# A change to a kernel

A Trainium2 kernel in Tile for eight cores. Each change is traced through the code before it is run; then its result is given, and at the end why.

## The inputs

From the reference program:

~~~python
D_MODEL = 1024
BATCH = 1
SEQ = 256
DEPTH = 2
ATT_HEADS = 8
ATT_KV_HEADS = 2
HEAD_DIM = 64
WINDOW = 128
ATT_BLOCK = 128
ATT_WIDTH = ATT_HEADS * HEAD_DIM
KV_WIDTH = ATT_KV_HEADS * HEAD_DIM
CONV_WIDTH = 512
CONV_K = 3
POOL_SIZES = (2, 4, 8, 16)
POOL_GROUP = 128
POOL_WIDTH = 512
SGU_GROUPS = 4
SGU_CHUNK = 128
SGU_WIDTH = 512
SGU_GROUP = SGU_WIDTH // SGU_GROUPS
N_BRANCH = 4
BRANCH_WIDTH = 512
IN_COLS = ATT_WIDTH + 2 * KV_WIDTH + 3 * CONV_WIDTH + POOL_WIDTH + 2 * SGU_WIDTH + N_BRANCH * D_MODEL
FFN_HIDDEN = 2816
N_EXPERTS = 8
TOP_K = 2
N_DENSE = (DEPTH + 1) // 2
N_MOE = DEPTH // 2
RMS_EPS = 1e-6
NEG_INF = -1e30
kernel_name = "hybrid_gated_multimixer_moe_trunk"
_drawn_inputs = setup_float32
def setup_float32(seed: int = 0) -> dict:
    key = jax.random.key(0)
    ks = jax.random.split(key, 24)
    nrm = lambda k, shape, scale: jax.random.normal(k, shape, jnp.float32) * scale
    gain = lambda k, shape: 1.0 + 0.05 * jax.random.normal(k, shape, jnp.float32)
    return {
        "x": nrm(ks[0], (BATCH, SEQ, D_MODEL), 1.0),
        "ln_mix_g": gain(ks[1], (DEPTH, D_MODEL)),
        "w_in": nrm(ks[2], (DEPTH, D_MODEL, IN_COLS), D_MODEL ** -0.5),
        "attn_sinks": nrm(ks[3], (DEPTH, ATT_HEADS), 1.0),
        "conv_w": nrm(ks[4], (DEPTH, CONV_K, CONV_WIDTH), CONV_K ** -0.5),
        "pool_w": nrm(ks[5], (DEPTH, len(POOL_SIZES), POOL_GROUP, POOL_GROUP), POOL_GROUP ** -0.5),
        "pool_scale": gain(ks[6], (DEPTH, POOL_WIDTH)),
        "sgu_w": nrm(ks[7], (DEPTH, SGU_GROUPS, SGU_CHUNK, SGU_CHUNK), SGU_CHUNK ** -0.5),
        "sgu_b": gain(ks[8], (DEPTH, SGU_GROUPS, SGU_CHUNK)),
        "w_branch": nrm(ks[9], (DEPTH, N_BRANCH, BRANCH_WIDTH, D_MODEL), BRANCH_WIDTH ** -0.5),
        "w_out": nrm(ks[10], (DEPTH, D_MODEL, D_MODEL), D_MODEL ** -0.5),
        "ln_ffn_g": gain(ks[11], (DEPTH, D_MODEL)),
        "dense_w_gate": nrm(ks[12], (N_DENSE, D_MODEL, FFN_HIDDEN), D_MODEL ** -0.5),
        "dense_w_up": nrm(ks[13], (N_DENSE, D_MODEL, FFN_HIDDEN), D_MODEL ** -0.5),
        "dense_w_down": nrm(ks[14], (N_DENSE, FFN_HIDDEN, D_MODEL), FFN_HIDDEN ** -0.5),
        "router_w": nrm(ks[15], (N_MOE, D_MODEL, N_EXPERTS), D_MODEL ** -0.5),
        "router_b": nrm(ks[16], (N_MOE, N_EXPERTS), 0.01),
        "moe_w_gate": nrm(ks[17], (N_MOE, N_EXPERTS, D_MODEL, FFN_HIDDEN), D_MODEL ** -0.5),
        "moe_w_up": nrm(ks[18], (N_MOE, N_EXPERTS, D_MODEL, FFN_HIDDEN), D_MODEL ** -0.5),
        "moe_w_down": nrm(ks[19], (N_MOE, N_EXPERTS, FFN_HIDDEN, D_MODEL), FFN_HIDDEN ** -0.5),
        "ln_final_g": gain(ks[20], (D_MODEL,)),
    }
def setup_float32(seed=0):
    import zlib
    import numpy as np
    out = dict(_drawn_inputs(seed))
    spreads = {}
    factors = {'attn_sinks': 2.871, 'router_b': 6.418}
    for name, (base, spread) in spreads.items():
        noise = np.random.default_rng([zlib.crc32(name.encode()), seed]).standard_normal(out[name].shape)
        drawn = base * np.exp(spread * noise) if base else spread * noise
        out[name] = __import__('jax').numpy.asarray(drawn.astype(out[name].dtype))
    for name, factor in factors.items():
        out[name] = (out[name] * factor).astype(out[name].dtype)
    return out
def setup_inputs():
    return {k: jnp.asarray(v).astype(jnp.bfloat16) for k, v in setup_float32(0).items()}
~~~

## The kernel

This version passes the check below.

~~~python
import ml_dtypes
import numpy as np
import concourse.bass as bass
from concourse import mybir
F32 = mybir.dt.float32
BF = mybir.dt.bfloat16
ALU = mybir.AluOpType
ACTF = mybir.ActivationFunctionType
AX = mybir.AxisListType
D = 1024
S = 256
IN_COLS = 7936
COL_Q, COL_K, COL_V, COL_C, COL_P, COL_U, COL_SV, COL_G = 0, 512, 640, 768, 2304, 2816, 3328, 3840
FH = 352
EH = 2816
NHT = 22
CAP = 96
EPS = 1e-6
ALL = ("core_a", "core_b", "hbm")
PAIR = ("core_a", "core_b")
def input_shard_spec():
    return {
        "attn_sinks": (None, ALL),
        "conv_w": (None, None, ALL),
        "pool_w": (None, PAIR, None, "hbm"),
        "pool_scale": (None, ALL),
        "sgu_w": (None, PAIR, None, None),
        "sgu_b": (None, PAIR, None),
        "w_branch": (None, "hbm", None, PAIR),
        "w_out": (None, None, ALL),
        "ln_ffn_g": (None, ALL),
        "dense_w_gate": (None, None, ALL),
        "dense_w_up": (None, None, ALL),
        "dense_w_down": (None, ALL, None),
        "moe_w_gate": (None, ALL, None, None),
        "moe_w_up": (None, ALL, None, None),
        "moe_w_down": (None, ALL, None, None),
    }
def _tables():
    p = np.arange(128)[:, None]
    f = np.arange(128)[None, :]
    ident = (p == f).astype(np.float32)
    neg = -1e30
    m_prev = np.where(f > p, 0.0, neg)
    m_cur = np.where(f <= p, 0.0, neg)
    amask = np.concatenate([m_cur, m_prev, m_cur], axis=1)
    upper = (p <= f).astype(np.float32)
    strict = (p < f).astype(np.float32)
    tab = np.concatenate([ident, amask, upper, strict], axis=1)
    bands = []
    t = np.arange(256)[None, :]
    s = np.arange(256)[:, None]
    for w in (2, 4, 8, 16):
        cnt = np.minimum(t + 1, w)
        m = ((s <= t) & (s > t - w)) / cnt - (s == t)
        bands.append(np.concatenate([m[:128, :128], m[:128, 128:], m[128:, 128:]], axis=1))
    bands = np.concatenate(bands, axis=1)
    f32 = np.broadcast_to(np.arange(256)[None, :], (128, 256))
    sel = np.concatenate([np.broadcast_to(np.eye(8)[e][None, :], (128, 8)) for e in range(8)], axis=1)
    return (tab.astype(ml_dtypes.bfloat16), bands.astype(ml_dtypes.bfloat16),
            np.ascontiguousarray(f32, dtype=np.float32), np.ascontiguousarray(sel, dtype=np.float32))
def kernel(tc, ins, outs):
    nc = tc.nc
    out = outs[0]
    pe, dve, act, pool_e, sp = nc.tensor, nc.vector, nc.scalar, nc.gpsimd, nc.sync
    pid = sp.partition_id()
    tab_np, bands_np, f32_np, sel_np = _tables()
    tab_d = nc.inline_tensor(tab_np, name="tab_c")
    bands_d = nc.inline_tensor(bands_np, name="bands_c")
    f32_d = nc.inline_tensor(f32_np, name="f32_c")
    sel_d = nc.inline_tensor(sel_np, name="sel_c")
    import contextlib
    es = contextlib.ExitStack()
    ET = mybir.EngineType
    with es:
        cst = es.enter_context(tc.sbuf_pool(name="cst", bufs=1))
        exch = es.enter_context(tc.sbuf_pool(name="exch", bufs=1))
        wts = es.enter_context(tc.sbuf_pool(name="wts", bufs=1))
        wk = es.enter_context(tc.sbuf_pool(name="wk", bufs=1))
        wk2 = es.enter_context(tc.sbuf_pool(name="wk2", bufs=2))
        ps = es.enter_context(tc.psum_pool(name="ps", bufs=1))
        cnt = [0]
        def T(pool, shape, dt=BF, name=None, tag=None, **kw):
            cnt[0] += 1
            nm = f"{name}_{cnt[0]}"
            return pool.tile(shape, dt, name=nm, tag=tag or nm, **kw)
        def mm(dt=F32, shape=None):
            return T(ps, shape or [128, 512], dt, name="mm", tag="mm", bufs=4)
        def sm(dt=F32, shape=None):
            return T(ps, shape or [128, 512], dt, name="sm", tag="sm", bufs=2)
        r_br = T(exch, [128, 8, 256], name="r_br")
        r_mg = T(exch, [128, 2, 8, 256], name="r_mg")
        r_x = T(exch, [128, 8, 256], name="r_x")
        r_st = T(exch, [128, 8, 2], F32, name="r_st")
        r_a2a = T(exch, [128, 8, 256], name="r_a2a")
        r_y = r_mg[:].rearrange("p i r f -> p (i r f)")[:, 0:1024].rearrange("p (r f) -> p r f", r=8)
        r_f = r_br[:]
        AG = dict(repeat="R p f -> S p R f")
        A2A = dict(rearrange="R p S f -> S p R f")
        NSEM = 18
        cc = es.enter_context(tc.collective(replica_groups=[list(range(8))],
                                            shared_outs=[r_br[:], r_mg[:], r_x[:], r_st[:], r_a2a[:]], sems=NSEM))
        nsem = [0]
        es.enter_context(tc.manual_schedule(engines={ET.PE, ET.DVE, ET.Activation, ET.Pool, ET.SP}))
        def send(dst, src, kind):
            sem = cc.sems[nsem[0]]
            nsem[0] += 1
            n = cc.remote_dma_broadcast_einops(dst, src, remote_sem=sem, **kind)
            return sem, n, dst
        def land(tok):
            cc.wait_inc(tok[0], tok[1], acquire=[tok[2]])
        SYNC = mybir.DependencyInfo(mybir.DependencyClass.Sync, mybir.DependencyReason.DATA)
        def load(out_, in_, gate=None):
            i = sp.dma_start(out=out_, in_=in_)
            if gate is not None:
                tc.add_manual_dep(i.ins, gate.ins.name, SYNC, reason="load order")
        def mul(out_, a, b):
            return dve.tensor_tensor(out=out_, in0=a, in1=b, op=ALU.mult)
        XT = 45056 + 19 * 4096
        xin = T(wts, [128, 2, D], name="xin", offset=XT + 4096)
        for b in range(2):
            load(xin[:, b], ins["x"][0, b * 128:b * 128 + 128])
        tab = T(cst, [128, 768], name="tab")
        ident, amask, upper, strict = tab[:, 0:128], tab[:, 128:512], tab[:, 512:640], tab[:, 640:768]
        act.dma_start(out=tab[:], in_=tab_d[:, :])
        gmix = T(cst, [128, 8], name="gmix")
        act.dma_start(out=gmix[:], in_=ins["ln_mix_g"][0].rearrange("(k p) -> p k", p=128),
                      allow_slow_non_contiguous=True)
        ones = T(cst, [128, 128], name="ones")
        dve.memset(ones[:], 1.0)
        onesf = T(cst, [128, 128], F32, name="onesf")
        dve.memset(onesf[:], 1.0)
        identf = T(cst, [128, 128], F32, name="identf")
        W_FFN = 24 * 1024 + 512
        WGU = 22 * 2048
        class MixW:
            pass
        def proj_tiles(w):
            w.w1 = T(wts, [128, 8, 384], name="w1", offset=0)
            w.w2 = T(wts, [128, 8, 256], name="w2", offset=6144)
        def rest_tiles(w):
            w.w3 = T(wts, [128, 8, 2, 256], name="w3", offset=10240)
            w.wb = T(wts, [128, 8, 256], name="wb", offset=18432)
            w.wo = T(wts, [128, 8, 128], name="wo", offset=22528)
        queue = []
        def feed(n, gate=None):
            for _ in range(n):
                queue.pop(0)(gate)
        def load_proj(w, l):
            src = ins["w_in"][l].rearrange("(k p) c -> p k c", p=128)
            def cols(dst, off, n):
                queue.append(lambda gate: load(dst, src[:, :, bass.ds(off, n)], gate))
            cols(w.w1[:, :, 0:64], pid * 64 + COL_Q, 64)
            cols(w.w1[:, :, 128:192], (pid // 4) * 64 + COL_K, 64)
            cols(w.w1[:, :, 64:128], pid * 64 + COL_C, 64)
            cols(w.w1[:, :, 192:256], pid * 64 + (COL_C + 512), 64)
            cols(w.w2[:, :, 0:64], (pid // 4) * 64 + COL_V, 64)
            cols(w.w2[:, :, 64:192], (pid // 2) * 128 + COL_P, 128)
            cols(w.w2[:, :, 192:256], pid * 64 + COL_SV, 64)
            cols(w.w1[:, :, 320:384], pid * 64 + (COL_C + 1024), 64)
            cols(w.w1[:, :, 256:320], pid * 64 + COL_U, 64)
        def load_gates(w, l, j, gate=None):
            src = ins["w_in"][l].rearrange("(k p) c -> p k c", p=128)
            load(w.w3[:, :, j, :],
                 src[:, :, bass.ds((pid % 2) * 2048 + (pid // 2) * 256 + (COL_G + j * 1024), 256)], gate)
        def load_branch(w, l, j, gate=None):
            load(w.wb[64 * j:64 * j + 64], ins["w_branch"][l, j].rearrange("(r p) c -> p r c", p=64), gate)
        def load_out(w, l, gate=None):
            load(w.wo[:], ins["w_out"][l].rearrange("(k p) c -> p k c", p=128), gate)
        mw0 = MixW()
        proj_tiles(mw0)
        rest_tiles(mw0)
        load_proj(mw0, 0)
        feed(9)
        load_gates(mw0, 0, 0)
        load_gates(mw0, 0, 1)
        load_branch(mw0, 0, 0)
        load_branch(mw0, 0, 1)
        load_out(mw0, 0)
        ppid = pool_e.partition_id()
        snk = T(cst, [128, 2], name="snk")
        pool_e.dma_start(out=snk[:], in_=ins["attn_sinks"].rearrange("l h -> h l").broadcast_to([128, 2]),
                         allow_slow_non_contiguous=True)
        convw = T(cst, [128, 2, 3], name="convw")
        pool_e.dma_start(out=convw[64:128], in_=ins["conv_w"].rearrange("l j c -> c l j"),
                         allow_slow_non_contiguous=True)
        sgw = T(cst, [128, 2, 128], name="sgw")
        pool_e.dma_start(out=sgw[:], in_=ins["sgu_w"].rearrange("l g t s -> t (l g) s"))
        sgb = T(cst, [1, 2, 128], name="sgb")
        pool_e.dma_start(out=sgb[:], in_=ins["sgu_b"].rearrange("l g t -> g l t"))
        bands = T(cst, [128, 384], name="bands")
        pool_e.dma_start(out=bands[:], in_=bands_d[:, bass.ds((ppid // 2) * 384, 384)])
        plw = T(cst, [128, 2, 64], name="plw")
        pool_e.dma_start(out=plw[:], in_=ins["pool_w"].rearrange("l g c d -> c (l g) d"))
        pls = T(cst, [64, 2], name="pls")
        pool_e.dma_start(out=pls[:], in_=ins["pool_scale"].rearrange("l c -> c l"), allow_slow_non_contiguous=True)
        xown = T(cst, [128, 2, 128], name="xown")
        gow = T(cst, [128, 4], name="gow")
        sel = T(cst, [128, 8], F32, name="sel")
        rw = T(cst, [128, 8, 8], name="rw")
        rb = T(cst, [128, 8], name="rb")
        gfin = T(cst, [128, 128], name="gfin")
        iota = T(cst, [128, 256], F32, name="iota")
        def late_params(gate):
            load(xown[:], ins["x"][0].rearrange("(b p) d -> p b d", p=128)[:, :, bass.ds(pid * 128, 128)], gate)
            sp.dma_start(out=gow[:, 0:2], in_=ins["ln_ffn_g"].rearrange("l p -> p l"), allow_slow_non_contiguous=True)
            sp.dma_start(out=gow[:, 2:3], in_=ins["ln_mix_g"][1:2].rearrange("l p -> p l")[bass.ds(pid * 128, 128)],
                         allow_slow_non_contiguous=True)
        def router_params(gate):
            load(sel[:], sel_d[:, bass.ds(pid * 8, 8)], gate)
            load(rw[:], ins["router_w"][0].rearrange("(k p) e -> p k e", p=128), gate)
            load(rb[:], ins["router_b"].broadcast_to([128, 8]), gate)
            load(gfin[:], ins["ln_final_g"][None, :][:, bass.ds(pid * 128, 128)].broadcast_to([128, 128]), gate)
            load(iota[:], f32_d[:, :], gate)
        late_params(None)
        negid = T(cst, [128, 128], name="negid")
        iotm = T(cst, [128, 256], F32, name="iotm")
        mhalf = T(cst, [128, 2], F32, name="mhalf")
        pool_e.memset(mhalf[:], -0.5)
        zpad = T(cst, [128, 258], name="zpad")
        pool_e.memset(zpad[:], 0.0)
        scrap = T(ps, [128, 512], F32, name="scrap", tag="scrap")
        def warm(n, after=None):
            for _ in range(n):
                pe.matmul(scrap[:], lhsT=ident, rhs=tab[:, 128:640], start=True, stop=True)
        gmixf = T(cst, [128, 8], F32, name="gmixf")
        dve.tensor_copy(gmixf[:], gmix[:])
        dve.tensor_copy(identf[:], ident)
        ssq = T(cst, [128, 2], F32, name="ssq")
        x0g = T(wts, [128, 8, 256], name="x0g", offset=XT + 8192)
        for b in range(2):
            junk = T(wts, [128, D], name="junk", offset=XT + b * 2048)
            act.activation(junk[:], xin[:, b], ACTF.Square, accum_out=ssq[:, b:b + 1])
        for k in range(0, 8, 2):
            tp = mm(BF, [128, 1024])
            for kk in range(2):
                for b in range(2):
                    pe.transpose(tp[:, kk * 256 + b * 128:kk * 256 + b * 128 + 128],
                                 xin[:, b, (k + kk) * 128:(k + kk + 1) * 128], ident)
            for kk in range(2):
                if kk:
                    act.activation(x0g[:, k + kk], tp[:, kk * 256:kk * 256 + 256], ACTF.Copy,
                                   scale=gmixf[:, k + kk:k + kk + 1])
                else:
                    dve.tensor_scalar(out=x0g[:, k + kk], in0=tp[:, kk * 256:kk * 256 + 256],
                                      scalar1=gmixf[:, k + kk:k + kk + 1], scalar2=None, op0=ALU.mult)
        def make_rstd(ssq_ap, out_=None):
            r = out_ if out_ is not None else T(wk2, [128, 2], F32, name="rstd", tag="rstd")
            dve.tensor_scalar(out=r[:], in0=ssq_ap, scalar1=1.0 / D, scalar2=EPS, op0=ALU.mult, op1=ALU.add)
            pool_e.tensor_tensor(out=r[:], in0=r[:], in1=mhalf[:], op=ALU.pow)
            return r
        def make_rbc(r):
            p = sm()
            for b in range(2):
                dgr = T(wk2, [128, 128], F32, name="dgr", tag="dgr")
                dve.tensor_scalar(out=dgr[:], in0=identf, scalar1=r[:, b:b + 1], scalar2=None, op0=ALU.mult)
                pe.matmul(p[:, b * 128:b * 128 + 128], lhsT=onesf, rhs=dgr[:], start=True, stop=True)
            bc = T(wk2, [128, 256], F32, name="rbc", tag="rbc")
            act.copy(bc[:], p[:, 0:256])
            return bc
        def ssq_landed():
            s_ = T(wk2, [128, 2], F32, name="ssx", tag="ssx")
            dve.tensor_reduce(out=s_[:], in_=r_st[:].rearrange("p r b -> p b r"), axis=AX.X, op=ALU.add)
            return s_
        xres = T(cst, [128, 256], F32, name="xres")
        xresg = T(cst, [128, 256], F32, name="xresg")
        gowf = T(cst, [128, 4], F32, name="gowf")
        hgow = T(cst, [128, 4], F32, name="hgow")
        snkn = T(cst, [128, 2], F32, name="snkn")
        snkf = T(cst, [128, 2], F32, name="snkf")
        plsf = T(cst, [64, 2], F32, name="plsf")
        rbf = T(cst, [128, 8], F32, name="rbf")
        cvf = T(cst, [128, 2, 3], F32, name="cvf")
        diag = []
        wsT = []
        def softmax_consts():
            dve.tensor_copy(snkf[:], snk[:])
            dve.tensor_scalar(out=snkn[:], in0=snk[:], scalar1=-1.0, scalar2=None, op0=ALU.mult)
            dve.tensor_copy(cvf[64:128], convw[64:128])
            for l in range(2):
                dg = T(cst, [128, 3, 64], name="cdiag")
                for j in range(3):
                    pool_e.tensor_scalar(out=dg[64:128, j], in0=tab[64:128, 64:128], scalar1=cvf[64:128, l, j:j + 1],
                                         scalar2=None, op0=ALU.mult)
                diag.append(dg)
        def sgu_consts():
            tp_ = sm(BF, [128, 1024])
            for l in range(2):
                pe.transpose(tp_[:, l * 128:128 + l * 128], sgw[:, l], ident)
            for l in range(2):
                w = T(cst, [128, 128], name="wsT")
                mul(w[:], tp_[:, l * 128:128 + l * 128], upper)
                wsT.append(w)
            dve.tensor_copy(plsf[:], pls[:])
        def residual_consts():
            tp_ = sm(BF, [128, 1024])
            for b in range(2):
                pe.transpose(tp_[:, b * 128:b * 128 + 128], xown[:, b], ident)
            dve.tensor_copy(gowf[:, 0:3], gow[:, 0:3])
            dve.tensor_scalar(out=hgow[:, 0:3], in0=gow[:, 0:3], scalar1=0.5, scalar2=None, op0=ALU.mult)
            dve.tensor_copy(xres[:], tp_[:, 0:256])
            dve.tensor_scalar(out=xresg[:], in0=xres[:], scalar1=gowf[:, 0:1], scalar2=None, op0=ALU.mult)
        def router_consts():
            dve.tensor_copy(rbf[:], rb[:])
            dve.tensor_scalar(out=negid[:], in0=ident, scalar1=-1024.0, scalar2=None, op0=ALU.mult)
            dve.tensor_scalar(out=iotm[:], in0=iota[:], scalar1=-1024.0, scalar2=None, op0=ALU.add)
        def send_stats(sqsrc):
            sq = T(wk, [128, 256], name="sq", tag="sq")
            act.activation(sq[:], sqsrc, ACTF.Square)
            p = sm()
            for b in range(2):
                pe.matmul(p[:, b:b + 1], lhsT=sq[:, b * 128:b * 128 + 128], rhs=ones[:, 0:1], start=True, stop=True)
            st = T(wk, [128, 2], F32, name="st", tag="st")
            gate = dve.tensor_copy(st[:], p[:, 0:2])
            return send(r_st[:], st[:], AG), gate
        def mixer(l, xg, tok, w, first_consts, loads):
            def proj(i):
                p = mm()
                for k in range(8):
                    pe.matmul(p[:, 0:256], lhsT=w.w1[:, k, i * 128:i * 128 + 128], rhs=xg[:, k, :],
                              start=(k == 0), stop=(k == 7))
                return p
            def vproj(b):
                p = mm()
                for k in range(8):
                    pe.matmul(p[:, 0:256], lhsT=xg[:, k, b * 128:b * 128 + 128], rhs=w.w2[:, k, :],
                              start=(k == 0), stop=(k == 7))
                return p
            if tok is None:
                rstd = make_rstd(ssq[:])
                warm(8)
                rbc = make_rbc(rstd)
                softmax_consts()
                p1 = proj(0)
                p2 = proj(1)
            else:
                land(tok[0])
                land(tok[1])
                rstd = make_rstd(ssq_landed()[:])
                p1 = proj(0)
                p2 = proj(1)
                rbc = make_rbc(rstd)
            t1 = T(wk, [128, 256], name="t1", tag="t31")
            t2 = T(wk, [128, 256], name="t2", tag="t32")
            t3 = T(wk, [128, 256], name="t3", tag="t33")
            vps = T(wk, [128, 2, 256], name="vps", tag="vps")
            ybr = T(wk, [128, 4, 2, 256], name="ybr", tag="ybr")
            th = T(wk, [128, 2, 2, 256], name="th", tag="ys")
            gall = T(wk, [128, 2, 2, 256], F32, name="gall", tag="hn")
            mall = T(wk, [128, 2, 2, 256], F32, name="mall", tag="pwT")
            def gates(j):
                p = mm()
                for i in range(2):
                    for k in range(8):
                        pe.matmul(p[:, i * 256:i * 256 + 256], lhsT=w.w3[:, k, j, i * 128:i * 128 + 128],
                                  rhs=xg[:, k, :], start=(k == 0), stop=(k == 7))
                g = gall[:, j]
                for i in range(2):
                    mul(g[:, i], p[:, i * 256:i * 256 + 256], rbc[:])
                act.activation(th[:, j], g, ACTF.Tanh, scale=0.5)
            mul(t1[:], p1[:, 0:256], rbc[:])
            mul(t2[:], p2[:, 0:256], rbc[:])
            pv0 = vproj(0)
            sc = sm()
            pe.matmul(sc[:, 0:384], lhsT=ident, rhs=amask, start=True, stop=False)
            pe.matmul(sc[:, 0:128], lhsT=t1[0:64, 0:128], rhs=t2[0:64, 0:128], start=False, stop=False)
            pe.matmul(sc[:, 128:384], lhsT=t1[0:64, 128:256], rhs=t2[0:64, 0:256], start=False, stop=True)
            act.activation(vps[:, 0], pv0[:, 0:256], ACTF.Copy, scale=rstd[:, 0:1])
            mx = T(wk2, [128, 2], F32, name="mx", tag="mx")
            dve.reduce_max(out=mx[:, 0:1], in_=sc[:, 0:128], axis=AX.X)
            dve.reduce_max(out=mx[:, 1:2], in_=sc[:, 128:384], axis=AX.X)
            nm = T(wk2, [128, 2], F32, name="nm", tag="nm")
            dve.tensor_scalar(out=nm[:], in0=mx[:], scalar1=-0.125, scalar2=snkn[:, l:l + 1], op0=ALU.mult, op1=ALU.min)
            pr = T(wk, [128, 384], name="pr", tag="pr")
            sums = T(wk2, [128, 2], F32, name="sums", tag="sums")
            se = T(wk2, [128, 2], F32, name="se", tag="se")
            act.activation(pr[:, 0:128], sc[:, 0:128], ACTF.Exp, bias=nm[:, 0:1], scale=0.125, accum_out=sums[:, 0:1])
            act.activation(pr[:, 128:384], sc[:, 128:384], ACTF.Exp, bias=nm[:, 1:2], scale=0.125,
                           accum_out=sums[:, 1:2])
            act.activation(se[:], nm[:], ACTF.Exp, bias=snkf[:, l:l + 1], scale=1.0)
            if tok is None:
                sgu_consts()
            p3 = proj(2)
            mul(t3[:], p3[:, 0:256], rbc[:])
            pool_e.tensor_tensor(out=zpad[64:128, 2:258], in0=t2[64:128], in1=t3[64:128], op=ALU.mult)
            pv1 = vproj(1)
            dve.tensor_tensor(out=sums[:], in0=sums[:], in1=se[:], op=ALU.add)
            dve.reciprocal(out=sums[:], in_=sums[:])
            prn = T(wk, [128, 384], name="prn", tag="prn")
            dve.tensor_scalar(out=prn[:, 0:128], in0=pr[:, 0:128], scalar1=sums[:, 0:1], scalar2=None, op0=ALU.mult)
            dve.tensor_scalar(out=prn[:, 128:384], in0=pr[:, 128:384], scalar1=sums[:, 1:2], scalar2=None,
                              op0=ALU.mult)
            act.activation(vps[:, 1], pv1[:, 0:256], ACTF.Copy, scale=rstd[:, 1:2])
            pp = mm()
            pe.matmul(pp[:, 0:128], lhsT=vps[:, 0, 64:192], rhs=bands[:, 0:128], start=True, stop=True)
            pe.matmul(pp[:, 128:256], lhsT=vps[:, 0, 64:192], rhs=bands[:, 128:256], start=True, stop=False)
            pe.matmul(pp[:, 128:256], lhsT=vps[:, 1, 64:192], rhs=bands[:, 256:384], start=False, stop=True)
            pl = T(wk, [128, 256], name="pl", tag="pl")
            act.copy(pl[:], pp[:, 0:256])
            sg = mm()
            for b in range(2):
                pe.matmul(sg[0:64, b * 128:b * 128 + 128], lhsT=vps[:, b, 192:256], rhs=wsT[l][:], start=True,
                          stop=False)
                pe.matmul(sg[0:64, b * 128:b * 128 + 128], lhsT=ones[0:1, 0:64], rhs=sgb[0:1, l], start=False,
                          stop=True)
            tpp = sm(BF, [128, 1024])
            for i in range(3):
                pe.transpose(tpp[:, i * 128:i * 128 + 128], prn[:, i * 128:i * 128 + 128], ident)
            pT = T(wk, [128, 384], name="pT", tag="pT")
            dve.tensor_copy(pT[:], tpp[:, 0:384])
            cp = mm()
            for j in range(3):
                pe.matmul(cp[64:128, 0:256], lhsT=diag[l][64:128, j], rhs=zpad[64:128, j:j + 256],
                          start=(j == 0), stop=(j == 2))
            pq = mm()
            pe.matmul(pq[0:64, 0:256], lhsT=plw[:, l], rhs=pl[:], start=True, stop=True)
            o = sm()
            pe.matmul(o[0:64, 0:128], lhsT=vps[:, 0, 0:64], rhs=pT[:, 0:128], start=True, stop=True)
            pe.matmul(o[0:64, 128:256], lhsT=vps[:, 0, 0:64], rhs=pT[:, 128:256], start=True, stop=False)
            pe.matmul(o[0:64, 128:256], lhsT=vps[:, 1, 0:64], rhs=pT[:, 256:384], start=False, stop=True)
            mul(ybr[64:128, 0, 1], sg[0:64, 0:256], t3[0:64])
            mul(ybr[64:128, 0, 0], cp[64:128, 0:256], t1[64:128])
            act.activation(ybr[0:64, 0, 1], pq[0:64, 0:256], ACTF.Copy, scale=plsf[:, l:l + 1])
            pool_e.tensor_copy(ybr[64:128, 1:4].rearrange("p s n t -> p s (n t)"),
                               ybr[64:128, 0:1].rearrange("p s n t -> p s (n t)").broadcast_to([64, 3, 512]))
            act.copy(ybr[0:64, 0, 0], o[0:64, 0:256])
            last = dve.tensor_copy(ybr[0:64, 1:4].rearrange("p s n t -> p s (n t)"),
                                   ybr[0:64, 0:1].rearrange("p s n t -> p s (n t)").broadcast_to([64, 3, 512]))
            tm = []
            tb = send(r_br[:], ybr[:].rearrange("p s n t -> p (s n) t"), A2A)
            if l == 0:
                proj_tiles(mw1)
                load_proj(mw1, 1)
            feed(loads[0], last)
            for j in range(2):
                gates(j)
            if tok is None:
                residual_consts()
            land(tb)
            for i in range(2):
                ups = [mm(), mm()]
                for r in range(8):
                    for j in range(2):
                        pe.matmul(ups[j][:, 0:256],
                                  lhsT=w.wb[64 * j:64 * j + 64, r, i * 128:i * 128 + 128],
                                  rhs=r_br[64 * j:64 * j + 64, r], start=(r == 0), stop=(r == 7))
                ms = mall[:, i]
                for j in range(2):
                    dve.scalar_tensor_tensor(out=ms[:, j], in0=th[:, j, i], scalar=1.0, in1=ups[j][:, 0:256],
                                             op0=ALU.add, op1=ALU.mult)
                mg = T(wk2, [128, 256], name="mg", tag="mg")
                last = dve.tensor_tensor(out=mg[:], in0=ms[:, 0], in1=ms[:, 1], op=ALU.add)
                tm.append(send(r_mg[:, i], mg[:], AG))
            warm(5)
            feed(loads[1], last)
            p = mm()
            for i in range(2):
                land(tm[i])
                for r in range(8):
                    pe.matmul(p[:, 0:256], lhsT=w.wo[:, 2 * (r // 2) + i], rhs=r_mg[:, i, r],
                              start=(i == 0 and r == 0), stop=(i == 1 and r == 7))
            return p
        def new_x(src, gcol, nextg):
            xs = T(wk, [128, 256], name="xs", tag="xs")
            dve.scalar_tensor_tensor(out=xs[:], in0=src, scalar=hgow[:, gcol:gcol + 1], in1=xresg[:],
                                            op0=ALU.mult, op1=ALU.add)
            tx = send(r_x[:], xs[:], AG)
            dve.scalar_tensor_tensor(out=xres[:], in0=src, scalar=0.5, in1=xres[:], op0=ALU.mult, op1=ALU.add)
            ts, gate = send_stats(xres[:])
            if nextg is not None:
                dve.tensor_scalar(out=xresg[:], in0=xres[:], scalar1=gowf[:, nextg:nextg + 1], scalar2=None,
                                  op0=ALU.mult)
            return xs, tx, ts, gate
        wfg = T(wts, [128, 8, FH], name="wfg", offset=W_FFN)
        wfu = T(wts, [128, 8, FH], name="wfu", offset=W_FFN + 5632)
        wfd = T(wts, [128, 3, D], name="wfd", offset=W_FFN + 11264)
        queue.append(lambda g: load(wfg[:], ins["dense_w_gate"][0].rearrange("(k p) c -> p k c", p=128), g))
        queue.append(lambda g: load(wfu[:], ins["dense_w_up"][0].rearrange("(k p) c -> p k c", p=128), g))
        queue.append(lambda g: load(wfd[:, 0:2], ins["dense_w_down"][0, 0:256].rearrange("(k p) c -> p k c", p=128), g))
        queue.append(lambda g: load(wfd[0:96, 2], ins["dense_w_down"][0, 256:352], g))
        feed(1)
        ORDER = [6, 7, 8, 9, 10, 0, 1, 2, 3, 4, 5]
        wgu, wdn = {}, {}
        def load_gu(c, q):
            t = T(wts, [128, 8, 256], name="wgu", offset=WGU + (c * 2 + q) * 4096)
            wgu[c, q] = t
            src = ins[("moe_w_gate", "moe_w_up")[q]][0, 0].rearrange("(k p) c -> p k c", p=128)
            queue.append(lambda g: load(t[:], src[:, :, c * 256:c * 256 + 256], g))
        def load_dn(c):
            t = T(wts, [128, 2, D], name="wdn", offset=c * 4096)
            wdn[c] = t
            src = ins["moe_w_down"][0, 0, c * 256:c * 256 + 256].rearrange("(k p) c -> p k c", p=128)
            queue.append(lambda g: load(t[:], src, g))
        mw1 = MixW()
        p = mixer(0, x0g, None, mw0, True, (2, 3))
        xs, tx, ts, gate = new_x(p[:, 0:256], 0, 2)
        rest_tiles(mw1)
        feed(7, gate)
        router_params(gate)
        for c in (6, 7):
            for q in range(2):
                load_gu(c, q)
        feed(3, gate)
        land(tx)
        land(ts)
        rstd = make_rstd(ssq_landed()[:])
        act_t = []
        rbc = None
        dacc = [T(ps, [128, 512], F32, name="dacc", tag="y0"), scrap, None, None]
        def ffn_down(h):
            n = 128 if h < 2 else 96
            for j in range(8):
                pe.matmul(dacc[j // 2][:, (j % 2) * 256:(j % 2) * 256 + 256],
                          lhsT=wfd[0:n, h, j * 128:j * 128 + 128], rhs=act_t[h][0:n], start=(h == 0 and j % 2 == 0),
                          stop=(h == 2 and j % 2 == 1))
        for h in range(3):
            n = 128 if h < 2 else 96
            pgu = mm()
            pg, pu = pgu[0:n, 0:256], pgu[0:n, 256:512]
            for dst, wf in ((pg, wfg), (pu, wfu)):
                for k in range(8):
                    pe.matmul(dst, lhsT=wf[:, k, h * 128:h * 128 + n], rhs=r_x[:, k], start=(k == 0), stop=(k == 7))
            if rbc is None:
                rbc = make_rbc(rstd)
            gs = T(wk2, [128, 256], F32, name="gs", tag="gs")
            mul(gs[0:n], pg, rbc[0:n])
            tt = T(wk2, [128, 256], F32, name="tt", tag="mt")
            act.activation(tt[0:n], gs[0:n], ACTF.Tanh, scale=0.5)
            us = T(wk2, [128, 256], F32, name="us", tag="g")
            mul(us[0:n], pu, rbc[0:n])
            dve.scalar_tensor_tensor(out=tt[0:n], in0=tt[0:n], scalar=1.0, in1=gs[0:n], op0=ALU.add, op1=ALU.mult)
            a = T(wk, [128, 256], name="a", tag=f"act{h}")
            mul(a[0:n], tt[0:n], us[0:n])
            act_t.append(a)
        dacc[2:4] = [sm(), sm()]
        for h in range(3):
            ffn_down(h)
        snd = T(wts, [128, 8, 256], name="snd", offset=XT + 4096)
        for j in range(4):
            d_ = snd[:, 2 * j:2 * j + 2].rearrange("p j t -> p (j t)")
            if j % 2:
                gate = act.copy(d_, dacc[j][:])
            else:
                dve.tensor_copy(d_, dacc[j][:])
        ta = send(r_a2a[:], snd[:], A2A)
        warm(5)
        load_gates(mw1, 1, 0, gate)
        land(ta)
        p = mm()
        for r in range(8):
            pe.matmul(p[:, 0:256], lhsT=ident, rhs=r_a2a[:, r], start=(r == 0), stop=(r == 7))
        warm(5)
        xs, tx, ts, gate = new_x(p[:, 0:256], 2, 1)
        load_gates(mw1, 1, 1, gate)
        load_branch(mw1, 1, 0, gate)
        load_branch(mw1, 1, 1, gate)
        load_out(mw1, 1, gate)
        for c in (8, 9, 10):
            for q in range(2):
                load_gu(c, q)
        feed(4, gate)
        router_consts()
        p = mixer(1, r_x, (tx, ts), mw1, False, (2, 1))
        xs, tx, ts, gate = new_x(p[:, 0:256], 1, None)
        load_dn(6)
        load_dn(7)
        for q in range(2):
            load_gu(0, q)
        load_dn(8)
        load_dn(9)
        for c in (1, 2):
            for q in range(2):
                load_gu(c, q)
        load_dn(10)
        load_dn(0)
        for c in (3, 4):
            for q in range(2):
                load_gu(c, q)
        load_dn(1)
        load_dn(2)
        for q in range(2):
            load_gu(5, q)
        for c in (3, 4, 5):
            load_dn(c)
        feed(len(queue), gate)
        xrt = T(wk, [128, 2, 128], F32, name="xrt")
        tpx = sm()
        for b in range(2):
            pe.transpose(tpx[:, b * 128:b * 128 + 128], xres[:, b * 128:b * 128 + 128], identf)
        dve.tensor_copy(xrt[:].rearrange("p b d -> p (b d)"), tpx[:, 0:256])
        land(tx)
        lgp = sm()
        for b in range(2):
            for k in range(8):
                pe.matmul(lgp[:, b * 8:b * 8 + 8], lhsT=r_x[:, k, b * 128:b * 128 + 128], rhs=rw[:, k],
                          start=(k == 0), stop=(k == 7))
        land(ts)
        rstd = T(wk, [128, 2], F32, name="rstdm")
        make_rstd(ssq_landed()[:], rstd)
        hn = T(wk, [128, 2, 8, 128], name="hn")
        for b in range(2):
            tp_ = mm(BF, [128, 1024])
            for k in range(8):
                pe.transpose(tp_[:, k * 128:k * 128 + 128], r_x[:, k, b * 128:b * 128 + 128], ident)
            act.activation(hn[:, b].rearrange("p k d -> p (k d)"), tp_[:], ACTF.Copy, scale=rstd[:, b:b + 1])
        lg = T(wk, [128, 2, 8], F32, name="lg")
        m8 = T(wk, [128, 2, 8], F32, name="m8")
        ix = T(wk, [128, 2, 8], mybir.dt.uint32, name="ix")
        ixf = T(wk, [128, 2, 2], F32, name="ixf")
        msk = T(wk, [128, 2, 8], name="msk")
        oh = T(wk, [128, 2, 8], F32, name="oh")
        cmb = T(wk, [128, 2, 8], F32, name="cmb")
        for b in range(2):
            dve.scalar_tensor_tensor(out=lg[:, b], in0=lgp[:, b * 8:b * 8 + 8], scalar=rstd[:, b:b + 1], in1=rbf[:],
                                     op0=ALU.mult, op1=ALU.add)
        for b in range(2):
            dve.max(out=m8[:, b], in_=lg[:, b])
        for b in range(2):
            dve.max_index(out=ix[:, b], in_max=m8[:, b], in_values=lg[:, b])
        dve.tensor_copy(ixf[:], ix[:, :, 0:2])
        for b in range(2):
            dve.tensor_scalar(out=oh[:, b], in0=iota[:, 0:8], scalar1=ixf[:, b, 0:1], scalar2=None, op0=ALU.is_equal)
        for b in range(2):
            dve.scalar_tensor_tensor(out=msk[:, b], in0=iota[:, 0:8], scalar=ixf[:, b, 1:2], in1=oh[:, b],
                                     op0=ALU.is_equal, op1=ALU.add)
        pos = sm()
        pe.matmul(pos[:, 0:8], lhsT=negid[:], rhs=msk[:, 0], start=True, stop=False)
        pe.matmul(pos[:, 0:8], lhsT=strict, rhs=msk[:, 0], start=False, stop=True)
        pe.matmul(pos[:, 8:16], lhsT=ones[:], rhs=msk[:, 0], start=True, stop=False)
        pe.matmul(pos[:, 8:16], lhsT=negid[:], rhs=msk[:, 1], start=False, stop=False)
        pe.matmul(pos[:, 8:16], lhsT=strict, rhs=msk[:, 1], start=False, stop=True)
        pe.matmul(pos[:, 16:24], lhsT=ones[:], rhs=msk[:, 0], start=True, stop=False)
        pe.matmul(pos[:, 16:24], lhsT=ones[:], rhs=msk[:, 1], start=False, stop=True)
        posw = T(wk, [128, 2, 8], F32, name="posw")
        po = T(wk, [128, 2], F32, name="po")
        for b in range(2):
            dve.scalar_tensor_tensor(out=posw[:, b], in0=pos[:, b * 8:b * 8 + 8], scalar=1.0, in1=sel[:], op0=ALU.mult,
                                     op1=ALU.mult, accum_out=po[:, b:b + 1])
        posm = T(wk, [128, 2, 8], F32, name="posm")
        pb0 = T(wk, [128, 2, CAP], name="pb", tag="pb")
        hg0 = T(wk, [128, 8, CAP], name="hg", tag="hg")
        pwT = T(wk, [128, 2, 8, 128], name="pwT", tag="pwT")
        pws = T(wk, [128, 2, 8, CAP], name="pws", tag="ybr")
        def pick(c0, n, pb):
            for b in range(2):
                dve.tensor_scalar(out=pb[:, b, 0:n], in0=iotm[:, c0:c0 + n], scalar1=po[:, b:b + 1], scalar2=None,
                                  op0=ALU.is_equal)
        def gather_rows(n, pb, hg):
            for k0 in (0, 4):
                q = mm()
                for k in range(4):
                    for b in range(2):
                        pe.matmul(q[:, k * n:k * n + n], lhsT=hn[:, b, k0 + k], rhs=pb[:, b, 0:n], start=(b == 0),
                                  stop=(b == 1))
                dst = hg[:, k0:k0 + 4, 0:n]
                if k0:
                    act.copy(dst, q[:, 0:4 * n].rearrange("p (k n) -> p k n", k=4))
                else:
                    dve.tensor_copy(dst, q[:, 0:4 * n].rearrange("p (k n) -> p k n", k=4))
        def combine_weights():
            dve.tensor_copy(posm[:].rearrange("p b e -> p (b e)"), pos[:, 0:16])
            dm = T(wk, [128, 2], F32, name="dm")
            dve.tensor_tensor(out=dm[:], in0=m8[:, :, 1], in1=m8[:, :, 0], op=ALU.subtract)
            ew = T(wk, [128, 2], F32, name="ew")
            act.activation(ew[:], dm[:], ACTF.Exp)
            w1t = T(wk, [128, 2], F32, name="w1t")
            dve.tensor_scalar(out=w1t[:], in0=ew[:], scalar1=2.0, scalar2=2.0, op0=ALU.mult, op1=ALU.add)
            dve.reciprocal(out=w1t[:], in_=w1t[:])
            mul(ew[:], ew[:], w1t[:])
            for b in range(2):
                dve.tensor_scalar(out=oh[:, b], in0=iota[:, 0:8], scalar1=ixf[:, b, 0:1], scalar2=w1t[:, b:b + 1],
                                  op0=ALU.is_equal, op1=ALU.mult)
                dve.tensor_scalar(out=cmb[:, b], in0=iota[:, 0:8], scalar1=ixf[:, b, 1:2], scalar2=ew[:, b:b + 1],
                                  op0=ALU.is_equal, op1=ALU.mult)
            dve.tensor_tensor(out=cmb[:], in0=cmb[:], in1=oh[:], op=ALU.add)
        def moe_pass(c0, n, hg, ry):
            it = iotm[:, c0:c0 + n]
            y0 = T(ps, [128, 512], F32, name="y0", tag="y0")
            y1 = scrap
            groups = [ORDER[i:i + 2] for i in range(0, 11, 2)]
            def scatter_weights(b):
                for e in range(8):
                    dve.tensor_scalar(out=pws[:, b, e, 0:n], in0=it, scalar1=posm[:, b, e:e + 1],
                                      scalar2=cmb[:, b, e:e + 1], op0=ALU.is_equal, op1=ALU.mult)
            def scatter_t(b):
                tq = sm(BF, [128, 1024])
                for e in range(8):
                    pe.transpose(tq[0:n, e * 128:e * 128 + 128], pws[:, b, e, 0:n], ident)
                act.copy(pwT[0:n, b].rearrange("p e t -> p (e t)"), tq[0:n, :])
            pend = None
            nd = 0
            def down(hts, aa):
                nonlocal nd
                for i, (c, h) in enumerate(hts):
                    for y, o0 in ((y0, 0), (y1, 512)):
                        pe.matmul(y[0:n, :], lhsT=aa[:, i * n:i * n + n], rhs=wdn[c][:, h, o0:o0 + 512],
                                  start=(nd == 0), stop=(nd == NHT - 1))
                    nd += 1
            for gi, grp in enumerate(groups):
                hts = [(c, h) for c in grp for h in range(2)]
                pg, pu = mm(), mm()
                for dst, q in ((pg, 0), (pu, 1)):
                    for i, (c, h) in enumerate(hts):
                        for k in range(8):
                            pe.matmul(dst[:, i * n:i * n + n], lhsT=wgu[c, q][:, k, h * 128:h * 128 + 128],
                                      rhs=hg[:, k, 0:n], start=(k == 0), stop=(k == 7))
                if pend is not None:
                    down(*pend)
                m = len(hts) * n
                tg = T(wk2, [128, 4 * CAP], F32, name="mt", tag="mt")
                act.activation(tg[:, 0:m], pg[:, 0:m], ACTF.Tanh, scale=0.5)
                dve.scalar_tensor_tensor(out=tg[:, 0:m], in0=tg[:, 0:m], scalar=1.0, in1=pg[:, 0:m], op0=ALU.add,
                                         op1=ALU.mult)
                aa = T(wk2, [128, 4 * CAP], name="ma", tag="ma")
                mul(aa[:, 0:m], tg[:, 0:m], pu[:, 0:m])
                pend = (hts, aa)
                if gi in (1, 2):
                    scatter_weights(gi - 1)
                if gi in (2, 3):
                    scatter_t(gi - 2)
            down(*pend)
            ys = T(wk, [128, 8, 128], name="ys", tag="ys")
            act.copy(ys[0:n, 0:4].rearrange("p s d -> p (s d)"), y0[0:n, :])
            dve.tensor_copy(ys[0:n, 4:8].rearrange("p s d -> p (s d)"), y1[0:n, :])
            ty = send(ry[0:n], ys[0:n], A2A)
            land(ty)
            fo = sm()
            for b in range(2):
                for e in range(8):
                    pe.matmul(fo[:, b * 128:b * 128 + 128], lhsT=pwT[0:n, b, e], rhs=ry[0:n, e], start=(e == 0),
                              stop=(e == 7))
            dve.tensor_tensor(out=xrt[:].rearrange("p b d -> p (b d)"), in0=fo[:, 0:256],
                              in1=xrt[:].rearrange("p b d -> p (b d)"), op=ALU.add)
        cmax = T(wk, [128, 1], F32, name="cmax")
        cmaxi = T(wk, [128, 1], mybir.dt.int32, name="cmaxi")
        dve.reduce_max(out=cmax[:], in_=pos[:, 16:24], axis=AX.X)
        dve.tensor_copy(cmaxi[:], cmax[:])
        pick(0, CAP, pb0)
        gather_rows(CAP, pb0, hg0)
        combine_weights()
        cv = nc.values_load(cmaxi[0:1, 0:1])
        with tc.If(cv > CAP):
            for i, c0 in enumerate(range(CAP, S, CAP)):
                n = min(CAP, S - c0)
                pbx = T(wk, [128, 2, CAP], name="pbx", tag="pb")
                pick(c0, n, pbx)
                gather_rows(n, pbx, r_br)
                moe_pass(c0, n, r_br, r_a2a[:].rearrange("p r f -> p (r f)")[:, (i % 2) * 1024:(i % 2) * 1024 + 1024]
                         .rearrange("p (r f) -> p r f", r=8))
        moe_pass(0, CAP, hg0, r_y)
        fst = T(wk, [128, 2], F32, name="fst", tag="st")
        for b in range(2):
            jk = T(wk2, [128, 128], F32, name="jk", tag="g")
            act.activation(jk[:], xrt[:, b], ACTF.Square, accum_out=fst[:, b:b + 1])
        fs = T(wk, [128, 2, 128], name="fs")
        for b in range(2):
            mul(fs[:, b], xrt[:, b], gfin[:])
        ts = send(r_st[:], fst[:], AG)
        tx = send(r_f, fs[:].rearrange("p b d -> p (b d)"), AG)
        land(ts)
        fr = make_rstd(ssq_landed()[:])
        land(tx)
        for b in range(2):
            ob = T(wts, [128, D], name="ob", offset=45056 + b * 2048)
            dve.tensor_scalar(out=ob[:].rearrange("p (r d) -> p r d", r=8), in0=r_f[:, :, b * 128:b * 128 + 128],
                              scalar1=fr[:, b:b + 1], scalar2=None, op0=ALU.mult)
            sp.dma_start(out=out[0, b * 128:b * 128 + 128, :], in_=ob[:])
~~~

## The check

Each version is built for the chip and then run in the instruction-level simulator with its race detector on. The run must end, and the outputs must be finite and agree with the reference within bounds. A version can fail by a data race, a semaphore race, a deadlock, NaN or inf, wrong values, a read of memory that it has not written, or a refusal by the build. The simulator fills memory that was never written with NaN and refuses most reads of bytes that still belong to an earlier tile. Tile gives a tile its slot at its first write; tiles of one tag take their slots in the order in which the code first writes them, while other ready work may be reordered; a deadlock over slots is found when the kernel is built. The race detector takes semaphore waits and drains, with what follows from them, as order. Queue order serves between TensorE's matmuls and transposes, except in the row-tile case below; on another engine it does not order a compute instruction's write after an earlier compute instruction's read, whatever the distance. It also counts as data races, when nothing orders them, two engines on one PSUM bank and 32-partition quadrant, reads included; two matmuls from different row tiles of one tiling mode into one bank and quadrant; and two Pool instructions in which different Q7 cores both read or both write the same 16 partitions, the cores being counted from each operand's start partition. A wait on an engine's compute instruction covers its earlier compute instructions. Most reads of SBUF or PSUM bytes last written under another tensor's name are refused, padding included.

## Change 1, to the kernel above

~~~diff
--- before.py
+++ after.py
@@ -97,7 +97,7 @@
         r_f = r_br[:]
         AG = dict(repeat="R p f -> S p R f")
         A2A = dict(rearrange="R p S f -> S p R f")
-        NSEM = 18
+        NSEM = 20
         cc = es.enter_context(tc.collective(replica_groups=[list(range(8))],
                                             shared_outs=[r_br[:], r_mg[:], r_x[:], r_st[:], r_a2a[:]], sems=NSEM))
         nsem = [0]
@@ -738,6 +738,26 @@
         pick(0, CAP, pb0)
         gather_rows(CAP, pb0, hg0)
         combine_weights()
+        moe_pass(0, CAP, hg0, r_y)
+        def final_norm():
+            fst = T(wk, [128, 2], F32, name="fst", tag="st")
+            for b in range(2):
+                jk = T(wk2, [128, 128], F32, name="jk", tag="g")
+                act.activation(jk[:], xrt[:, b], ACTF.Square, accum_out=fst[:, b:b + 1])
+            fs = T(wk, [128, 2, 128], name="fs")
+            for b in range(2):
+                mul(fs[:, b], xrt[:, b], gfin[:])
+            ts = send(r_st[:], fst[:], AG)
+            tx = send(r_f, fs[:].rearrange("p b d -> p (b d)"), AG)
+            land(ts)
+            fr = make_rstd(ssq_landed()[:])
+            land(tx)
+            for b in range(2):
+                ob = T(wts, [128, D], name="ob", offset=45056 + b * 2048)
+                dve.tensor_scalar(out=ob[:].rearrange("p (r d) -> p r d", r=8), in0=r_f[:, :, b * 128:b * 128 + 128],
+                                  scalar1=fr[:, b:b + 1], scalar2=None, op0=ALU.mult)
+                sp.dma_start(out=out[0, b * 128:b * 128 + 128, :], in_=ob[:])
+        final_norm()
         cv = nc.values_load(cmaxi[0:1, 0:1])
         with tc.If(cv > CAP):
             for i, c0 in enumerate(range(CAP, S, CAP)):
@@ -747,21 +767,4 @@
                 gather_rows(n, pbx, r_br)
                 moe_pass(c0, n, r_br, r_a2a[:].rearrange("p r f -> p (r f)")[:, (i % 2) * 1024:(i % 2) * 1024 + 1024]
                          .rearrange("p (r f) -> p r f", r=8))
-        moe_pass(0, CAP, hg0, r_y)
-        fst = T(wk, [128, 2], F32, name="fst", tag="st")
-        for b in range(2):
-            jk = T(wk2, [128, 128], F32, name="jk", tag="g")
-            act.activation(jk[:], xrt[:, b], ACTF.Square, accum_out=fst[:, b:b + 1])
-        fs = T(wk, [128, 2, 128], name="fs")
-        for b in range(2):
-            mul(fs[:, b], xrt[:, b], gfin[:])
-        ts = send(r_st[:], fst[:], AG)
-        tx = send(r_f, fs[:].rearrange("p b d -> p (b d)"), AG)
-        land(ts)
-        fr = make_rstd(ssq_landed()[:])
-        land(tx)
-        for b in range(2):
-            ob = T(wts, [128, D], name="ob", offset=45056 + b * 2048)
-            dve.tensor_scalar(out=ob[:].rearrange("p (r d) -> p r d", r=8), in0=r_f[:, :, b * 128:b * 128 + 128],
-                              scalar1=fr[:, b:b + 1], scalar2=None, op0=ALU.mult)
-            sp.dma_start(out=out[0, b * 128:b * 128 + 128, :], in_=ob[:])
+            final_norm()
~~~

### Trace

1. The diff, hunk by hunk.
 - `NSEM = 18` becomes `NSEM = 20`: the size of `cc.sems`, indexed by `nsem[0]` in `send`.
 - After `combine_weights()`: `moe_pass(0, CAP, hg0, r_y)` is now emitted ahead of the `If`. It touches `pws`, `pwT`, `wgu`, `wdn`, `r_mg` (through `r_y`), `y0`, `scrap`, tags `mm`/`sm`/`mt`/`ma`/`ys`, and `xrt`.
 - New `final_norm()`, called at once: tags `st`, `g`, `rstd`, `ssx`, a fresh `fs` per call, `r_st`, `r_f` (= `r_br`), two `ob` tiles in `wts` at offsets 45056 and 47104, and `out`.
 - `values_load` and the `If` now follow that call.
 - The tail after the `If` goes; `final_norm()` is called again inside the `If` after the overflow loop.

2. Semaphore count. Each mixer sends `tb` and two `tm` (3). Each `new_x` sends `tx` and `ts` (2). Mixer 0 gives 3, the first `new_x` brings 5, `ta` 6, the second `new_x` 8, mixer 1 11, the third `new_x` 13. The main pass takes index 13 and the first `final_norm` takes 14 and 15. The loop `range(96, 256, 96)` gives c0 = 96 (n = 96) and c0 = 192 (n = 64), indices 16 and 17. The second `final_norm` takes 18 and 19. Twenty sends, `NSEM = 20`, each with its own semaphore. No wait can be met by another send's increments.

3. Values of the reordered sum. Does the early pass use anything produced in the `If`? `hg0` is filled by `gather_rows(CAP, pb0, hg0)` before it, `posm` and `cmb` by `combine_weights()`, and `xrt` by the `dve.tensor_copy` from `tpx`. Each pass only adds into `xrt`, so adding the main pass first changes nothing but rounding order. If `cv > CAP`, the second `final_norm` recomputes from the full `xrt` and rewrites `out`. The arithmetic closes.

4. `r_br` across cores. The first `tx` of `final_norm` lands in `r_br`; then `r_f` is read by DVE, and in the `If` `gather_rows(n, pbx, r_br)` overwrites it locally. Could a peer's first `tx` arrive after that local write? `land(tx)` stands before the reads and awaits the whole send, so no. Could a peer's second `tx` arrive while the matmuls still read `r_br` as `hg`? The peer sends it after landing the c0 = 192 `ty`, which includes this core's `ys`. That `ys` comes after `down(*pend)`, hence after the last gate and up matmuls. The order holds through semaphores.

5. `r_st` across cores. The second `ts` writes `r_st`, read earlier by `ssq_landed()` of the first call. The peer's second `ts` follows its landing of the overflow `ty`; this core's `ys` includes `dve.tensor_copy(ys[0:n, 4:8]...)`, later on DVE than the `tensor_reduce`. A wait on that copy covers the reduction. This closes. `r_a2a` halves 0:1024 and 1024:2048 are separate for i = 0 and i = 1, and their previous reader was the dense combination.

6. Tags in `wk`. `pbx` replaces `pb0` under tag `pb`; the last reader of `pb0` is the `gather_rows` already emitted. `ys`, `y0`, `st` are written, read and then taken by the next tile in code order. `pws` and `pwT` are single tiles, rewritten after their earlier readers. A second `fs` costs 512 bytes per partition, since its tag is its unique name. These close.

7. `wts` and its explicit offsets. The line is `ob = T(wts, [128, D], name="ob", offset=45056 + b * 2048)`. With D = 1024 in bf16, each `ob` is 2048 bytes: `ob` 0 holds 45056 to 47104 and `ob` 1 holds 47104 to 49152. What else lives there? `WGU = 22 * 2048` = 45056, and `load_gu` places `wgu[c, q]` at `WGU + (c * 2 + q) * 4096`. For c = 0, q = 0 that is 45056, with size 8 × 256 × 2 = 4096 bytes, ending at 49152. The two `ob` tiles cover exactly `wgu[0, 0]`, chunk 0 of expert gate weights.

8. Is `wgu[0, 0]` dead at the first `ob`? Before the change every `moe_pass` stood ahead of the `ob` writes. Now there is one pass, then `final_norm()`, then the `If` with two more. Inside each, `ORDER = [6, 7, 8, 9, 10, 0, ...]` makes `groups` (6,7), (8,9), (10,0), (1,2), (3,4), (5). Group 2 runs `pe.matmul(dst..., lhsT=wgu[c, q][:, k, ...], ...)` with c = 0, q = 0, for k = 0 to 7 and h = 0, 1. So `wgu[0, 0]` is read in the passes at c0 = 96 and 192, after `ob` has been written in program text. No line reloads it: `load_gu(0, q)` runs once, before `feed(len(queue), gate)`.

9. What this does to the slot. `ob` gets its bytes at its first write, the DVE `tensor_scalar` in the first `final_norm`. Those bytes are free only when `wgu[0, 0]` is released, and a release depends on all accessors of the tile, the matmuls in the `If` included. So `ob` 0 needs the `If`'s matmuls to be past.

10. Can the `If` go ahead of `ob`? `tc.manual_schedule(engines={PE, DVE, Activation, Pool, SP})` lists every engine, which points to the written order being kept. The `If` is also scheduled as one unit, and DVE has instructions inside it (`pick`, `scatter_weights`) after the `ob` write on its queue. Data tie them as well: the `If`'s `gather_rows` writes `r_br`, which the `ob` `tensor_scalar` must read first as `r_f`. So `ob` waits for the release of `wgu[0, 0]`, the release waits for the `If`, and the `If` waits for the `ob` instruction. That is a cycle, independent of `cv`, because both accessors are traced whatever the runtime branch does.

11. The second `ob` pair, in the `If`, comes after the last reader of `wgu[0, 0]` in program text; whether it would wait only for the first pair is left open. The two writes of `out` are by DMAs from SP to the same DRAM rows, tracked as a write after a write. The two writes of `out` add no fault. The moved `values_load` reads `cmaxi`, still written by `dve.tensor_copy(cmaxi[:], cmax[:])` beforehand.

12. Weighing. A fault stands: the first `ob` tiles take over the bytes of a weight tile that later passes still read. It is met at slot allocation in the build, on every schedule. Had allocation let it through, the alternative would be a refused read of `wgu[0, 0]` under another tile's bytes, but the release rule puts the cycle first. The forecast is a deadlock over slots, found when the kernel is built.

Verdict before the run: it deadlocks (chance of passing: 4 in 100).

### Result

The version deadlocked.

~~~text
concourse.bass_interp.DeadlockException: Deadlock detected!
Tile ob_289_1669 (needed by I-1670, InstTensorScalarPtr from kernel.py::757) is waiting for a slot of tag 'ob_289' (without tag= or offset=, a tile's tag is its name) of pool 'wts' (bufs=1); live tiles on the bytes of that tag's free slots: wgu_203_985.
If tiles on the same bytes must be live at the same time, give one of them other bytes, for example with offset= or a larger ring window.
Core 0, ins I-1671, InstDMACopy from kernel.py::759 deadlocked waiting for instruction I-1670, InstTensorScalarPtr from kernel.py::757 to complete in instruction I-1671
Core 0, ins I-1673, InstTensorScalarPtr from kernel.py::757 deadlocked waiting for instruction I-1670, InstTensorScalarPtr from kernel.py::757 to start in instruction I-1673
Core 0, ins I-1674, InstDMACopy from kernel.py::759 deadlocked waiting for instruction I-1673, InstTensorScalarPtr from kernel.py::757 to complete in instruction I-1674
Core 0, ins I-1674, InstDMACopy from kernel.py::759 deadlocked waiting for instruction I-1671, InstDMACopy from kernel.py::759 to start in instruction I-1674
Core 0, ins I-1679, InstTensorLoad from kernel.py::761 deadlocked waiting for instruction I-1673, InstTensorScalarPtr from kernel.py::757 to start in instruction I-1679
Core 0, ins I-1680, InstTensorLoad from kernel.py::761 deadlocked waiting for instruction I-1674, InstDMACopy from kernel.py::759 to start in instruction I-1680
Core 0, ins I-1682, BassTileConditionalBlock from kernel.py::762 deadlocked waiting for instruction I-1670, InstTensorScalarPtr from kernel.py::757 to complete in instruction I-1682
Core 0, ins I-1682, BassTileConditionalBlock from kernel.py::762 deadlocked waiting for instruction I-1674, InstDMACopy from kernel.py::759 to complete in instruction I-1682
Core 0, ins I-1682, BassTileConditionalBlock from kernel.py::762 deadlocked waiting for instruction I-1671, InstDMACopy from kernel.py::759 to complete in instruction I-1682
[cut]
~~~

## Trying a fix

Steps 7 to 10 found this fault: `ob_289_1669`, needed by I-1670 (kernel.py::757), waits on live `wgu_203_985`, while the conditional block I-1682 (kernel.py::762) waits for I-1670. A repair must supply dead bytes; `wk` tag `hn`, last used by `gall`, has 4096.

~~~diff
--- before.py
+++ after.py
@@ -753,9 +753,9 @@
             fr = make_rstd(ssq_landed()[:])
             land(tx)
-            for b in range(2):
-                ob = T(wts, [128, D], name="ob", offset=45056 + b * 2048)
-                dve.tensor_scalar(out=ob[:].rearrange("p (r d) -> p r d", r=8), in0=r_f[:, :, b * 128:b * 128 + 128],
+            ob = T(wk, [128, 2, D], name="ob", tag="hn")
+            for b in range(2):
+                dve.tensor_scalar(out=ob[:, b].rearrange("p (r d) -> p r d", r=8), in0=r_f[:, :, b * 128:b * 128 + 128],
                                   scalar1=fr[:, b:b + 1], scalar2=None, op0=ALU.mult)
-                sp.dma_start(out=out[0, b * 128:b * 128 + 128, :], in_=ob[:])
+                sp.dma_start(out=out[0, b * 128:b * 128 + 128, :], in_=ob[:, b])
         final_norm()
         cv = nc.values_load(cmaxi[0:1, 0:1])
~~~

One 4096-byte `ob` fits the slot that `gall` left after the second mixer, so no slot wait crosses the `If`; the `ob` inside it waits only for the earlier output DMAs. SBUF does not grow: the failing version counts to about 212480 of about 212,800 bytes, so fresh bytes in `wts` would not have fitted. The remaining risk is a hidden fault around sends or buffers reused in the `If`. Chance of passing: 82 in 100.

The patched version passed the check.

The passing run confirms that moving `ob` to tag `hn` cures the slot cycle, with the early pass and both `final_norm` calls kept; the patched version was not run on a chip. With one tile for both halves, the write of half 0 inside the `If` also waits for the earlier DMA of half 1; in the failing version the message already lists both output DMAs among those that the conditional block waits for. The printed result does not show whether the arm of the `If` was taken in the run. The SBUF total in the forecast is a hand count. `r_x`, dead once `hn` is built, is another place, untested.

## Why change 1 failed

The rule that decides the case is this: a tile takes its slot at its first write, and an older tile on the same bytes is released only after all its accessors, those inside a conditional arm included. In the passing kernel the `ob` writes stood after every `moe_pass`, so no reader of `wgu[0, 0]` was left when they took its bytes.

On a chip. The build stops while the instructions are being ordered, so no program exists and nothing reaches a chip.

The trace in hindsight. The forecast was right, by the true cause: steps 7 to 10 decide the case and hold. The message settles the doubt in step 10 on whether the `If` could go ahead, without the inference from `manual_schedule`. Step 2's count of 20 sends recounts correctly. Step 12's alternative, "a refused read of `wgu[0, 0]`", was not run. Step 11's question whether the second pair "would wait only for the first pair" was not tested on the `wts` bytes; the patched version passes with both calls of `final_norm` on other bytes.

To carry over. When code that first writes a tile at an explicit offset or under a shared tag is moved ahead of other code, list the tiles on those bytes and look for later accesses to them, inside a conditional arm included. A later access that must itself wait for the new write closes a cycle if the new tile can take no other slot.
